# A change to a kernel

A Trainium2 kernel in raw Bass. Each change is traced through the code before it is run; then its result is given, and at the end why.

## The inputs

From the reference program:

~~~python
D_MODEL = 1024
BATCH = 1
SEQ = 256
DEPTH = 2
D_CONV_A = 512
CONV_A_WIDTH = 3
D_CONV_B = 512
CONV_B_WIDTH = 31
N_HEADS = 16
HEAD_DIM = 64
D_ATTN = N_HEADS * HEAD_DIM
BLOCK_Q = 128
N_GROUPS = 4
EXPERTS_PER_GROUP = 8
N_EXPERTS = N_GROUPS * EXPERTS_PER_GROUP
TOP_K = 2
D_EXPERT = 512
ROW_CHUNK = 256
LN_EPS = 1e-5
DEEPNORM_ALPHA = (2 * DEPTH) ** 0.25
DEEPNORM_BETA = (8 * DEPTH) ** -0.25
N_EVEN = (DEPTH + 1) // 2
N_ODD = DEPTH // 2
D_IN_EVEN = 3 * D_CONV_A + 2 * D_CONV_B
D_MIX_EVEN = D_CONV_A + D_CONV_B
RMS_EPS = 1e-6
ROPE_THETA = 500000.0
SSD_HEAD_DIM = 64
SSD_D_INNER = D_MODEL
SSD_HEADS = SSD_D_INNER // SSD_HEAD_DIM
SSD_GROUPS = 4
SSD_D_STATE = 128
SSD_CONV = 4
SSD_CHUNK = 256
SSD_CONV_DIM = SSD_D_INNER + 2 * SSD_GROUPS * SSD_D_STATE
DIL_PAIRS = ((128, 1), (512, 4), (2048, 16))
DIL_HEAD_DIM = 64
DIL_HEADS_PER_GROUP = 8
DIL_HEADS = DIL_HEADS_PER_GROUP * len(DIL_PAIRS)
DIL_QKV = DIL_HEADS * DIL_HEAD_DIM
MOBA_HEAD_DIM = 64
def setup_inputs(seed=0):
    out = dict(first_inputs(seed))
    for name, value in second_inputs(seed + 1).items():
        if name != "x":
            out[name + "_2"] = value
    return out
def setup_inputs(seed=0):
    import zlib
    import numpy as np
    out = dict(_drawn_inputs(seed))
    spreads = {}
    factors = {'even_conv_b_bias': 3.97,
     'even_norm_b_b': 7.411,
     'router_group_b': 8.0,
     'router_expert_b': 6.291,
     'even_conv_b_2': 6.188,
     'even_q_norm_2': 8.0,
     'even_k_norm_2': 8.0,
     'odd_norm_w_2': 5.751,
     'odd_q_norm_2': 8.0,
     'odd_k_norm_2': 8.0}
    for name, (base, spread) in spreads.items():
        noise = np.random.default_rng([zlib.crc32(name.encode()), seed]).standard_normal(out[name].shape)
        drawn = base * np.exp(spread * noise) if base else spread * noise
        out[name] = jnp.asarray(drawn.astype(out[name].dtype))
    for name, factor in factors.items():
        out[name] = (out[name] * factor).astype(out[name].dtype)
    return out
~~~

## The kernel

This version passes the check below. Parts that the changes do not touch are left out, as marked.

~~~python
from contextlib import ExitStack
import numpy as np
import concourse.bass as bass
from concourse import mybir
F32 = mybir.dt.float32
I32 = mybir.dt.int32
ALU = mybir.AluOpType
ACT = mybir.ActivationFunctionType
AX = mybir.AxisListType.X
P = 128
TOK = 256
D = 1024
KT = D // P
ALPHA = 4 ** 0.25
LN_EPS, RMS_EPS = 1e-5, 1e-6
# ... lines 16 to 32 left out
HEAD_COLS = 384
# ... lines 34 to 37 left out
ARENA = 15800
STAGE_CHUNKS = [7, QUAD_CHUNKS * QUADS, 8, QUAD_CHUNKS * QUADS, 19, 10]
BASE = [sum(STAGE_CHUNKS[:n]) for n in range(len(STAGE_CHUNKS))]
CONV, MOE0, STICK, MOE1, SSD, MOBA = range(6)
# ... lines 42 to 98 left out
def build(nc, a, out, first=0, last=5):
    on = range(first, last + 1)
# ... lines 101 to 111 left out
    with ctx:
# ... lines 113 to 115 left out
        def sem(name):
            if name not in sems:
                sems[name] = ctx.enter_context(nc.semaphore(name))
            return sems[name]
# ... lines 120 to 126 left out
        arena = sb("arena", ARENA)
        ps = ctx.enter_context(nc.psum_tensor("ps", [P, 8, 512], F32))
# ... lines 129 to 142 left out
        ident, ones = C("ident"), C("ones")
# ... lines 144 to 158 left out
        gate = sm(2, "p (t n) -> p t n", t=2)
# ... lines 160 to 231 left out
        yg = r(D)
# ... lines 233 to 235 left out
        back = root_w[:, 2 * P:2 * P + TOK]
# ... lines 237 to 239 left out
        sk_v = r(2 * D, "p (t c) -> p t c", t=2)
        sk_z, sk_l, sk_sp, sk_a = (
            r(4 * HEAD_COLS, "p (b h c) -> p b h c", b=2, h=2) for _ in range(4))
        xa = arena[:, 0:16 * TOK].rearrange("p (m t) -> p m t", m=16)
        mixT12 = arena[:, 0:12 * TOK].rearrange("p (k t) -> p k t", k=12)
        r = Region(4096)
        ss_z = r(2 * D, "p (t c) -> p t c", t=2)
        ss_pad = r(2 * 4 * (TOK + 3), "p (b m t) -> p b m t", b=2, m=4)
        ss_x = r(2 * D, "p (t c) -> p t c", t=2)
# ... lines 249 to 251 left out
        ss_y = r(2 * D, "p (t c) -> p t c", t=2)
        ss_s = r(400)
        dt_v = [ss_s[:, 32 * n:32 * n + 32].rearrange("p (t h) -> p t h", t=2) for n in range(8)]
        ss_ss = ss_s[:, 256:264]
        at_v = arena[:, 2048:3072].rearrange("p (t c) -> p t c", t=2)
        at_pT = arena[:, 3072:3072 + 2 * HEAD_COLS].rearrange("p (h c) -> p h c", h=2)
        def sq_words(n):
            at = 0 if n == 0 and SSD in on else 4096
            return arena[:, at:at + D]
        def rope_words(n):
            at = D + (0 if n == 0 and SSD in on else 4096)
            return arena[:, at:at + 512].rearrange("p (n t h j) -> p n t h j", n=4, t=2, h=8)
        r = Region(6144)
        at_qk = r(2 * D, "p (t c) -> p t c", t=2)
        r = Region(6144 + 2 * 4 * (TOK + 3))
        at_qkT = r(KT * TOK, "p (k t) -> p k t", k=KT)
        at_o_words = r(4 * D)
        at_oT = at_o_words[:, 0:3 * D].rearrange("p (g k t) -> p g k t", g=3, k=4)
        at_g4 = at_o_words[:, 3 * D:4 * D].rearrange("p (k t) -> p k t", k=4)
        at_g5 = at_o_words[:, 2 * D:4 * D].rearrange("p (k t) -> p k t", k=8)
        at_p = ln_w[:, 0:2 * HEAD_COLS].rearrange("p (h c) -> p h c", h=2)
        at_sm = ln_w[:, 2 * HEAD_COLS:4 * HEAD_COLS].rearrange("p (h c) -> p h c", h=2)
        at_stat = ln_w[:, 4 * HEAD_COLS:]
        at_h = at_qk
        junk = at_qkT.rearrange("p k t -> p (k t)").rearrange("p (t c) -> p t c", t=2)
        def stat(n0, n, **dims):
            return at_stat[:, n0:n0 + n].rearrange(
                "p (g t h) -> p g t h" if "g" in dims else "p (t h) -> p t h", **dims)
        head_v, head_y, head_w = (stat(32 * n, 32, g=2, t=2) for n in range(3))
        at_nmx = stat(96, 16, t=2)
        at_mx, at_den, at_wt = (stat(112 + 48 * n, 48, g=3, t=2) for n in range(3))
        at_em, at_ed = (stat(256 + 48 * n, 48, g=3, t=2) for n in range(2))
        at_lm, at_ls = stat(352, 16, t=2), stat(368, 16, t=2)
        def layer_no(stage):
            return sum(s in on for s in (MOE0, MOE1) if s <= stage)
        def g_no(n):
            return n if SSD in on else n - 3
        def taken(n):
            n = n if SSD in on else n + 3
            return (0, 3, 6, 10, 14)[n] - (0 if SSD in on else 10)
        def qk_turn(n):
            return f"qk{n if SSD in on else n + 3}"
# ... lines 294 to 298 left out
        def _(sp):
# ... lines 300 to 357 left out
            for t in range(2):
                sp.wait_ge(x_ready[t], len(on))
# ... lines 360 to 362 left out
        def _(pool):
            step = Steps(pool, "pool_step")
            def rotate(grp, gains):
                mul = ALU.mult
                for w in range(2):
# ... lines 368 to 376 left out
                    pool.wait_ge(sem("at_proj"), taken(grp) + w + 1)
# ... lines 378 to 396 left out
                    pool.sem_inc(sem("at_qk"), 1)
            pool.wait_ge(const_in, 32)
            for n, stage in enumerate(on):
                if stage <= MOE1:
# ... lines 401 to 406 left out
                    for k, v in enumerate((a[f"ln_{kind}_g"], a[f"ln_{kind}_b"])):
                        pool.dma_start(lnr[:, k, :], v[stage // 2:stage // 2 + 1, :]
                                       .broadcast_to([P, D])).then_inc(ln_in, 16)
                if stage == STICK:
                    for pr in range(SB_PAIRS):
                        sp = sk_sp[:, pr % 2]
                        pool.wait_ge(sem("sk_sp"), pr + 1)
                        pool.tensor_tensor(sp, sp, C("stick_mul").unsqueeze(1)
                                           .broadcast_to([P, 2, HEAD_COLS]), ALU.mult)\
                            .then_inc(sem("sk_spm"), 1)
                gains = Q("qk4") if stage == SSD else Q("qk5")
                if stage == SSD:
# ... lines 419 to 424 left out
                    pool.wait_ge(sem("ss_rstd"), 1)
                    pool.tensor_tensor(y4, y4, ss_ss.unsqueeze(2).broadcast_to([P, 8, 256]),
# ... lines 427 to 429 left out
                if stage == MOBA:
                    rotate(g_no(3), gains)
                    rotate(g_no(4), gains)
        @block.tensor
        def _(pe):
            def transposes(name, src, ready=lambda t, kk: None, tiles=(0, 1)):
                for b in range(2 * tiles[0], 2 * tiles[-1] + 2):
                    t, kk = b // 2, b % 2
                    ready(t, kk)
                    for j in range(4):
                        k = 4 * kk + j
                        ins = pe.transpose(bank(b)[:, j * P:(j + 1) * P],
                                           src[:, t, k * P:(k + 1) * P], ident)
# ... lines 443 to 445 left out
            def normed(stage):
                def ready(t, kk):
                    if kk == 0 and stage != first:
                        pe.wait_ge(sem("x_half"), 2 * (stage - first - 1) + t + 1)
                    elif stage != first or kk == 0:
# ... lines 451 to 466 left out
                        ins = pe.matmul(bank(b0 + t), xT[:, k, t * P:(t + 1) * P], w[:, k, :],
                                        start=(k == 0), stop=(k == KT - 1))
                ins.then_inc(chunk_done, 1)
            def residual(scale, tiles=(0, 1)):
                for t in tiles:
# ... lines 472 to 493 stand in the diff
                    for t in range(2):
                        before(c, t)
                        output_tile(g0, n_chunks, mixT, scale, c, t)
            def conv_mixers():
                g = base[CONV]
# ... lines 499 to 525 left out
                output_tile(g + 5, 2, cv_mixT, C("alpha"), 0, 0, True)
# ... lines 527 to 531 left out
                output_tile(g + 5, 2, cv_mixT, C("alpha"), 0, 1, True)
                pe.wait_ge(sem("cv_mixed"), 4)
                output(g + 5, 2, cv_mixT, C("alpha"), 1)
            def moe_round(tag, rnd, chunk, arrived, peeled, place):
# ... lines 536 to 550 left out
                def quad(i, chunk_at):
                    def spin(b):
                        if not isinstance(i, int):
                            for _ in range(SPINS):
                                pe.matmul(ps[:, b, 0:TOK], ident, x[:, 0, 0:TOK],
                                          start=True, stop=True, skip_group_check=True)
                    def up(e):
                        if e >= 2:
                            pe.wait_ge(s("hidden_turned"), i * QUAD + (n2 * QUAD + e - 1))
                        for half in range(2):
# ... lines 561 to 565 left out
                            for k in range(4):
                                for q in range(QUAD):
                                    ins = pe.matmul(
# ... lines 569 to 574 left out
                                        skip_group_check=True)
                            ins.then_inc(chunk, 1)
                            spin(6)
                    def turn_hidden(e):
                        pe.wait_ge(s("hidden"), i * QUAD + (n2 * QUAD + e + 1))
                        pe.transpose(ps[:, 4 + e % 2, 0:P], hid[:, e % 2, :],
                                     ident).then_inc(s("turning"), 1)
# ... lines 582 to 598 left out
                    for k in range(4):
                        arrived(pe, i, 2 * QUAD + k)
                        w = chunk_at(2 * QUAD + k)
                        for n in range(2):
                            for e in range(QUAD):
                                ins = pe.matmul(ps[e * SLOTS:(e + 1) * SLOTS, 6 + n, :],
# ... lines 605 to 607 left out
                                                skip_group_check=True)
# ... lines 609 to 623 left out
            def experts(stage, layer):
                no, name = layer_no(stage), f"x{stage}"
# ... lines 626 to 632 left out
                def logits(t):
                    pe.wait_ge(sem("lgT_moved"), 2 * (no - 1) + t + 1)
# ... lines 635 to 645 left out
                pe.wait_ge(sem("chosen"), no)
# ... lines 647 to 671 left out
                with pe.If(n > SLOTS):
                    pe.sem_inc(sem(f"m{layer}_more_chunk"), 1)
# ... lines 674 to 682 left out
                    pe.sem_inc(sem(f"m{layer}_more_over"), 1)
            def stick_breaking():
# ... lines 685 to 722 left out
                def later(pr):
# ... lines 724 to 726 left out
                    for hh in range(2):
                        b, m = 2 + hh, sk_sp[:, pr % 2, hh, :]
                        pe.matmul(ps[:, b, 0:TOK], C("from_on"), m[:, 0:TOK], start=True,
                                  stop=False, skip_group_check=True)
                        pe.matmul(ps[:, b, P:TOK], ones, m[:, TOK:HEAD_COLS], start=False,
                                  stop=True, skip_group_check=True)
# ... lines 733 to 735 left out
                def mix(pr):
# ... lines 737 to 740 left out
                    for first_tile in (True, False):
                        for hh in range(2):
                            h, w = 2 * pr + hh, sk_a[:, pr % 2, hh, :]
                            o = ps[64 * hh:64 * hh + 64, 4 + pr % 2, 0:TOK]
                            if first_tile:
                                pe.matmul(o, sk_v[:, 0, h * 64:(h + 1) * 64], w[:, 0:TOK],
                                          start=True, stop=False, skip_group_check=True)
                            else:
                                ins = pe.matmul(o[:, P:], sk_v[:, 1, h * 64:(h + 1) * 64],
                                                w[:, TOK:HEAD_COLS], start=False, stop=True,
                                                skip_group_check=True)
                    ins.then_inc(sem("sk_o"), 1)
                z(0)
                for n in range(SB_PAIRS + 2):
# ... lines 755 to 760 left out
                    if n == SB_PAIRS:
                        pe.wait_ge(sem("sk_z"), SB_PAIRS)
                        pe.wait_ge(sem("sk_oT"), 4)
                        output_tile(g + 6, 2, sk_mixT, C("alpha"), 0, 0)
                    if n == SB_PAIRS + 1:
                        pe.wait_ge(sem("sk_d"), SB_PAIRS)
                        output_tile(g + 6, 2, sk_mixT, C("alpha"), 0, 1)
# ... lines 768 to 772 left out
                output(g + 6, 2, sk_mixT, C("alpha"), 1)
            projected = [0]
            holder = {}
            def half(kind, g, part, b):
                if part == 0:
                    if b in holder:
                        pe.wait_ge(sem("at_proj"), holder[b])
                    projected[0] += 1
                    holder[b] = projected[0]
                    arrive(pe, g)
                w = slot8[slot(g)]
                if kind == "gate":
# ... lines 785 to 787 left out
                                            w[:, k, m * P:(m + 1) * P], xT[:, k, :],
                                            start=(k == 0), stop=(k == KT - 1))
                else:
                    for k in range(KT):
                        ins = pe.matmul(bank(b + part), xT[:, k, part * P:(part + 1) * P],
                                        w[:, k, :], start=(k == 0), stop=(k == KT - 1))
                if part == 1:
                    ins.then_inc(chunk_done, 1)
# ... lines 796 to 806 stand in the diff
                pe.wait_ge(sem("at_proj"), projected[0])
                transposes(qk_turn(grp), at_qk)
                wait_T(qk_turn(grp))
                units = [(kind, g, part) for kind, g in ahead for part in range(2)]
                def fill():
                    if units:
                        half(*units.pop(0), 0)
                    elif extra:
                        extra.pop(0)()
                def scores(pr):
# ... lines 817 to 819 left out
                    for hh in range(2):
                        h = 2 * pr + hh
                        p0, b = 64 * hh, 2 + hh
# ... lines 823 to 828 left out
                def turn_p(pr):
                    n = 4 * grp + pr
                    pe.wait_ge(sem("at_p"), 4 * (n + 1))
                    if n:
                        pe.wait_ge(sem("at_pT_moved"), 2 * n)
                    for hh in range(2):
                        for c in range(3):
                            ins = pe.transpose(ps[:, 4 + hh, c * P:(c + 1) * P],
                                               at_p[:, hh, c * P:(c + 1) * P], ident)
                    ins.then_inc(sem("at_turned"), 1)
                def mix(pr):
                    n = 4 * grp + pr
                    pe.wait_ge(sem("at_pT_moved"), 2 * (n + 1))
                    if grp and pr % 2 == 0:
                        pe.wait_ge(sem("at_o_moved"), 2 * grp - 1 + pr // 2)
                    b, c = 6 + pr // 2, (pr % 2) * TOK
                    for first_tile in (True, False):
                        for hh in range(2):
                            h, w = 2 * pr + hh, at_pT[:, hh, :]
                            o = ps[64 * hh:64 * hh + 64, b, c:c + TOK]
                            if first_tile:
                                pe.matmul(o, at_v[:, 0, h * 64:(h + 1) * 64], w[:, 0:TOK],
                                          start=True, stop=False, skip_group_check=True)
                            else:
                                ins = pe.matmul(o[:, P:], at_v[:, 1, h * 64:(h + 1) * 64],
                                                w[:, TOK:HEAD_COLS], start=False, stop=True,
                                                skip_group_check=True)
# ... lines 856 to 865 left out
            def ssd_dilated():
                g = base[SSD]
# ... lines 868 to 888 left out
                for u in range(4):
# ... lines 890 to 892 left out
                    for j in range(4):
                        ins = pe.transpose(bank(2 + u % 2)[:, j * P:(j + 1) * P],
                                           xa[:, 4 * (u % 2) + j, (u // 2) * P:(u // 2 + 1) * P],
                                           ident)
# ... lines 897 to 907 left out
                def run_sum(h):
# ... lines 909 to 911 left out
                    pe.matmul(o, av[:, 0, h:h + 1].broadcast_to([P, P]),
                              con[:, CONST["upto"][0]:CONST["ones"][1]], start=True, stop=False,
                              skip_group_check=True)
                    pe.matmul(ps[:, 4 + h % 2, P:TOK], av[:, 1, h:h + 1].broadcast_to([P, P]),
                              C("upto"), start=False, stop=True,
                              skip_group_check=True).then_inc(sem("ss_sum"), 1)
# ... lines 918 to 933 left out
                        half(*units.pop(0), 6)
                pe.wait_ge(sem("ss_y_taken"), 1)
                attention(0, [(kind, g + 9 + n) for n, kind in enumerate("qkv")])
                pe.wait_ge(sem("at_proj"), projected[0])
                pe.wait_ge(sem("ss_y"), 1)
# ... lines 939 to 959 stand in the diff
                           lambda t, kk: pe.wait_ge(sem(f"h_ready{t}"),
                                                    2 if first <= SSD else 1))
                wait_T("h5")
                for n, kind in enumerate(("q", "k", "v", "gate")):
                    for part in range(2):
                        half(kind, g + n, part, 4 + 2 * (n % 2))
                no = 1 if SSD in on else 0
                attention(g_no(3), [(kind, g + 4 + n) for n, kind in enumerate("qkv")])
                def first_weights():
# ... lines 969 to 983 stand in the diff
                   MOE1: lambda: experts(MOE1, 1), SSD: ssd_dilated, MOBA: block_attention}
            for stage in on:
                run[stage]()
        @block.scalar
        def _(act):
# ... lines 989 to 994 left out
            def move_T(name, dst, scale=1.0, banks=None):
                for b in banks or ((0, 2) if name[0] == "q" else (0, 1)):
                    act.wait_ge(transposed, 4 * turn[name] + b + 1)
                    kk = b % 2
                    act.activation(dst[:, 4 * kk:4 * kk + 4, (b // 2) * P:(b // 2 + 1) * P],
                                   bank(b).rearrange("p (k c) -> p k c", k=4), ACT.Copy,
                                   scale=scale).then_inc(moved_T, 1)
            def done(g):
                act.wait_ge(chunk_done, g + 1)
            def root(n, at=0):
# ... lines 1005 to 1008 left out
                act.activation(y, y, ACT.Exp, scale=-0.5).then_inc(sem("roots"), 1)
            def two_banks(b):
                return ps[:, b:b + 2, :]
            def conv_mixers():
# ... lines 1013 to 1016 left out
                for m in range(4):
                    for k in range(DIAG_TAPS):
                        at = m * CONV_B + VECTOR_TAPS + k
                        act.activation(cv_diag[:, m, k, :], ident, ACT.Copy,
                                       scale=taps[:, at:at + 1]).then_inc(sem("cv_diag"), 1)
# ... lines 1022 to 1025 left out
                act.activation(cv_a.rearrange("p (b m) t -> p b (m t)", b=2), two_banks(4),
                               ACT.Copy).then_inc(sem("cv_a_out"), 1)
# ... lines 1028 to 1031 left out
                for m in range(4):
                    act.activation(cv_mixT[:, 4 + m, :], cv_g[:, m, :], ACT.Silu,
                                   bias=Q("norm_b")[:, m:m + 1], scale=Q("norm_g")[:, m:m + 1])\
# ... lines 1035 to 1038 left out
            def moe_round(tag, rnd, chunk, first_chunk):
# ... lines 1040 to 1042 left out
                def move_xg(count):
                    act.wait_ge(s("gathered"), count)
                    act.activation(xg[:, 4:8, :], ps[:, 7, :].rearrange("p (k s) -> p k s", k=4),
                                   ACT.Copy).then_inc(s("xg_high"), 1)
                move_xg(n1 * 2 + 2)
                with act.Fori(0, QUADS) as i:
                    def move_hidden(e):
                        act.wait_ge(s("turning"), i * QUAD + (n2 * QUAD + e + 1))
                        act.activation(hidT[:, e, :], ps[:, 4 + e % 2, 0:P],
                                       ACT.Copy).then_inc(s("hidden_turned"), 1)
# ... lines 1053 to 1059 left out
                    act.activation(back, ps[:, 4, 0:TOK], ACT.Copy).then_inc(s("back_moved"), 1)
# ... lines 1061 to 1063 left out
                    act.activation(yg[:, 0:512], bank(6), ACT.Copy).then_inc(s("yg_moved"), 1)
            def experts(stage, layer):
                def move_lgT(t):
                    act.wait_ge(sem("routed"), 2 * (layer_no(stage) - 1) + t + 1)
                    act.activation(lgT[0:36, t * P:(t + 1) * P], ps[0:36, 6, t * P:(t + 1) * P],
                                   ACT.Copy).then_inc(sem("lgT_moved"), 1)
# ... lines 1070 to 1089 left out
            def stick_breaking():
# ... lines 1091 to 1115 left out
                for n in range(SB_PAIRS + 2):
                    if n < SB_PAIRS:
                        act.wait_ge(sem("sk_az"), n + 1)
                        step.run(act.activation(sk_l[:, n % 2], sk_l[:, n % 2], ACT.Exp,
                                                scale=-1.0))
# ... lines 1121 to 1131 left out
                    if n >= 2:
                        act.wait_ge(sem("sk_o"), n - 1)
                        act.activation(sk_mixT[:, n - 2, :], ps[:, 4 + n % 2, 0:TOK], ACT.Copy)\
# ... lines 1135 to 1137 left out
            def take(grp, kind, g, b=0):
                act.wait_ge(chunk_done, g + 1)
                if kind in "qk":
# ... lines 1141 to 1145 left out
                    ins = act.activation(at_qk[:, :, w:w + 512], two_banks(b), ACT.Copy)
                elif kind == "v":
                    if grp:
                        act.wait_ge(sem("at_mixed"), 4 * grp)
                    ins = act.activation(at_v, two_banks(b), ACT.Copy)
# ... lines 1151 to 1153 left out
                ins.then_inc(sem("at_proj"), 1)
            def gate_T(kind):
                return {"gate4": at_g4, "gate5": at_g5[:, 0:4], "gate6": at_g5[:, 4:8]}[kind]
            def head_root(grp, kind):
# ... lines 1158 to 1160 left out
                act.activation(head_y[:, w], head_y[:, w], ACT.Exp, scale=-0.5)\
                    .then_inc(sem("head_y"), 1)
            def attention(grp, out_g, ahead, between=lambda pr: None):
                move_T(qk_turn(grp), at_qkT, 0.125)
                def exps(pr):
                    n = 4 * grp + pr
                    act.wait_ge(sem("at_max"), n + 1)
                    if n:
                        act.wait_ge(sem("at_turned"), n)
                    for hh in range(2):
                        for t in range(2):
                            h = 2 * pr + hh
                            c = slice(0, P) if t == 0 else slice(P, HEAD_COLS)
                            act.activation(at_p[:, hh, c], at_sm[:, hh, c], ACT.Exp,
                                           bias=at_nmx[:, t, h:h + 1],
                                           accum_out=at_den[:, out_g, t, h:h + 1])\
                                .then_inc(sem("at_p"), 1)
                def move_pT(pr):
                    n = 4 * grp + pr
                    act.wait_ge(sem("at_turned"), n + 1)
                    if n:
                        act.wait_ge(sem("at_mixed"), n)
                    act.activation(at_pT[:, 0, :], ps[:, 4, 0:HEAD_COLS], ACT.Copy)\
                        .then_inc(sem("at_pT_moved"), 1)
                qk_ahead = len(ahead) == 3
                exps(0)
                move_pT(0)
                between(0)
                exps(1)
                take(grp + 1, *ahead[0])
                move_pT(1)
                between(1)
                exps(2)
                if qk_ahead:
                    head_root(grp + 1, "q")
                move_pT(2)
                exps(3)
                if qk_ahead:
                    take(grp + 1, *ahead[1])
                move_pT(3)
                if qk_ahead:
                    head_root(grp + 1, "k")
                    take(grp + 1, *ahead[2])
            def rms(stage):
                for t in range(2):
                    wait_x(act, stage, (t,))
                    act.activation(junk[:, t, :], x[:, t, :], ACT.Square,
                                   accum_out=mv[:, t, 0:1]).then_inc(sem("h_sq"), 1)
                root(2)
            def ssd_dilated():
                g = base[SSD]
                rms(SSD)
                act.wait_ge(sem("ss_dabs"), 1)
                step.run(act.activation(dt_v[2], dt_v[1], ACT.Exp, scale=-1.0))
# ... lines 1215 to 1218 left out
                for c in range(4):
                    done(g + c)
                    for m in range(4):
# ... lines 1222 to 1225 left out
                        act.activation(ss_pad[:, c % 2, m, 3:3 + TOK], src, ACT.Copy)\
                            .then_inc(sem("ss_taken"), 1)
                        act.activation(xa[:, k, :], src, ACT.Identity, bias=b[:, k:k + 1],
                                       scale=w[:, k, 3:4]).then_inc(sem("ss_taken"), 1)
# ... lines 1230 to 1238 left out
                for q in range(4):
                    act.wait_ge(sem("ss_bc"), q + 1)
                    act.activation(ss_cb[:, q, :], ps[:, 4 + q, 0:HEAD_COLS], ACT.Copy)\
# ... lines 1242 to 1250 left out
                def between(pr):
                    if pr == 0:
                        act.wait_ge(sem("ss_gated"), 2)
                        for t in range(2):
                            for q in range(4):
                                act.activation(ss_z[:, t, q * 256:(q + 1) * 256], ss_y[:, t, q * 256:(q + 1) * 256],
                                               ACT.Square,
                                               accum_out=ss_ss[:, 4 * t + q:4 * t + q + 1])\
                                    .then_inc(sem("ss_sq"), 1)
                        act.wait_ge(sem("ss_sq"), 8)
                    else:
                        root(8)
                attention(0, 0, [(kind, g + 9 + n) for n, kind in enumerate("qkv")], between)
                attention(1, 1, [(kind, g + 12 + n) for n, kind in enumerate("qkv")])
                attention(2, 2, [("gate4", g + 15)])
                roots_table()
                act.wait_ge(sem("at_em"), 1)
                act.activation(at_em, at_em, ACT.Exp).then_inc(sem("at_em_exp"), 1)
            def block_attention():
                g = base[MOBA]
                rms(MOBA)
                n = g_no(3)
                take(n, "q", g, 4)
                take(n, "k", g + 1, 6)
                head_root(n, "q")
                head_root(n, "k")
                take(n, "v", g + 2, 4)
                take(n, "gate5", g + 3, 6)
                roots_table()
                attention(n, 0, [(kind, g + 4 + c) for c, kind in enumerate("qkv")])
                attention(n + 1, 1, [("gate6", g + 7)])
            if first != CONV:
                act.wait_ge(const_in, 32)
            run = {CONV: conv_mixers, MOE0: lambda: experts(MOE0, 0), STICK: stick_breaking,
                   MOE1: lambda: experts(MOE1, 1), SSD: ssd_dilated, MOBA: block_attention}
            for stage in on:
                run[stage]()
        @block.vector
        def _(dve):
            step = Steps(dve, "dve_step")
# ... lines 1291 to 1294 left out
            def move_T(name, dst, banks=None, column=None):
                if banks is None:
                    banks = (1, 3) if name[0] == "q" else (2, 3)
                for b in banks:
# ... lines 1299 to 1304 left out
                    else:
                        f = column[:, 4 * kk:4 * kk + 4].unsqueeze(2).broadcast_to([P, 4, P])
# ... lines 1307 to 1314 left out
            def root_begin(o, i, scale, eps, at=0):
                v, y, w = root_parts(o, at)
                dve.tensor_scalar(v, i, scale, eps, mul, add).then_inc(sem("squares"), 1)
# ... lines 1318 to 1326 left out
            def inv_root(o, i, scale, eps):
                root_end(o, root_begin(o, i, scale, eps))
            def layer_norm(stage):
                rows = 32 * (stage - first + 1)
                begun = {}
                def arrived(t):
                    if stage in (MOE0, MOE1):
                        dve.wait_ge(sem("m_scattered"), 2 * QUADS * layer_no(stage) - 1 + t)
                    elif t == 0:
# ... lines 1336 to 1470 left out
            def experts(stage, layer):
                no = layer_no(stage)
                dve.memset(rankm[:, :, 32:], 0.0).then_inc(sem("padded"), 1)
                move_T(f"x{stage}", xT, banks=(3,))
                dve.wait_ge(sem("padded"), no)
                dve.wait_ge(sem("logits"), no)
# ... lines 1477 to 1483 left out
                dve.wait_ge(sem("exp_arg"), 2 * no - 1)
# ... lines 1485 to 1497 left out
                def spread(o, i):
                    return dve.tensor_tensor(o.rearrange("p t (g j) -> p t g j", g=4),
                                             g1h.unsqueeze(3).broadcast_to(four),
                                             i.unsqueeze(2).broadcast_to(four), mul)
                spread(s32, s8).then_inc(sem("chosen"), 1)
                dve.tensor_tensor(gap, top[:, 1, :, 0], top[:, 0, :, 0], sub)\
                    .then_inc(sem("exp_arg"), 1)
                dve.wait_ge(sem("exp_out"), 2 * no - 1)
                gt = gate[:, :, 0]
                step.run(dve.tensor_reduce(gt, ge, AX, add))
                dve.wait_ge(sem("chosen"), no)
                dve.wait_ge(sem("ranked"), no)
# ... lines 1510 to 1513 left out
                dve.wait_ge(sem("exp_out"), 2 * no)
# ... lines 1515 to 1524 left out
                dve.wait_ge(sem("totalled"), no)
# ... lines 1526 to 1544 left out
            def stick_breaking():
# ... lines 1546 to 1561 left out
                def logs(pr):
# ... lines 1563 to 1569 left out
                    dve.scalar_tensor_tensor(w, w, 0.0, C("stick_add").unsqueeze(1)
                                             .broadcast_to([P, 2, HEAD_COLS]), ALU.min, add)\
# ... lines 1572 to 1581 left out
            def rms_norm(no):
                dve.wait_ge(sem("h_sq"), 2 * no)
                inv_root(rstd[:, :, 0], mv[:, :, 0], 1.0 / D, RMS_EPS)
# ... lines 1585 to 1587 left out
            def mean_squares(grp, kind):
                w = int(kind == "k")
                dve.wait_ge(sem("at_sq"), 2 * grp + w + 1)
                if grp:
                    dve.wait_ge(sem("at_qk"), 2 * (grp - 1) + w + 1)
                step.run(dve.tensor_reduce(head_w[:, w].rearrange("p t h -> p (t h)"),
                                           sq_words(grp).rearrange("p (h d) -> p h d", d=64),
# ... lines 1595 to 1601 stand in the diff
                    dve.wait_ge(sem("at_scored"), n + 1)
                    if n:
                        dve.wait_ge(sem("at_p"), 4 * n)
                    dve.tensor_tensor(at_sm, ps[:, 2:4, 0:HEAD_COLS],
                                      mask.unsqueeze(1).broadcast_to([P, 2, HEAD_COLS]), add)\
                        .then_inc(sem("at_masked"), 1)
                    dve.wait_ge(sem("at_masked"), n + 1)
                    hs = slice(2 * pr, 2 * pr + 2)
                    mx = at_mx[:, out_g]
                    step.add(dve.tensor_reduce(mx[:, 0, hs], at_sm[:, :, 0:P], AX, ALU.max))
                    step.add(dve.tensor_reduce(mx[:, 1, hs], at_sm[:, :, P:], AX, ALU.max))
                    step.settle()
                    dve.tensor_scalar(at_nmx[:, :, hs], mx[:, :, hs], -1.0, None, mul)\
                        .then_inc(sem("at_max"), 1)
                def move_pT(pr):
                    n = 4 * grp + pr
                    dve.wait_ge(sem("at_turned"), n + 1)
                    if n:
                        dve.wait_ge(sem("at_mixed"), n)
                    dve.tensor_copy(at_pT[:, 1, :], ps[:, 5, 0:HEAD_COLS])\
                        .then_inc(sem("at_pT_moved"), 1)
                def move_o(b):
                    dve.wait_ge(sem("at_mixed"), 4 * grp + 2 * b + 2)
                    dve.tensor_copy(at_oT[:, out_g, 2 * b:2 * b + 2, :],
                                    bank(6 + b).rearrange("p (k t) -> p k t", k=2))\
                        .then_inc(sem("at_o_moved"), 1)
                masked(0)
# ... lines 1629 to 1639 stand in the diff
                if qk_ahead:
                    mean_squares(grp + 1, "k")
                last()
                move_o(1)
            def ssd_dilated():
                g = base[SSD]
# ... lines 1646 to 1651 left out
                step.run(dve.tensor_tensor(
                    d[0], ps[:, 0, 0:32].rearrange("p (t h) -> p t h", t=2),
                    Q("dt_b").unsqueeze(1).broadcast_to([P, 2, 16]), add))
# ... lines 1655 to 1658 left out
                dve.scalar_tensor_tensor(d[5], d[6], -1.0,
                                         d[4][:, 0:1, :].broadcast_to([P, 2, 16]), mul, mul)\
# ... lines 1661 to 1685 left out
                for t in range(2):
                    step.add(dve.tensor_tensor(
                        yh[t], xh[t], Q("d_skip").unsqueeze(2).broadcast_to(hd), mul))
                step.settle()
                for t in range(2):
                    step.add(dve.tensor_tensor(
                        xh[t], xh[t], d[6][:, t, :].unsqueeze(2).broadcast_to(hd), mul))
                step.settle()
                dve.sem_inc(sem("ss_xdt"), 1)
# ... lines 1695 to 1715 left out
                    if n in (6, 10):
                        mean_squares(0, "qk"[(n - 6) // 4])
                dve.wait_ge(sem("ss_yh"), SSD_HEADS)
                for t in range(2):
                    v = ss_y[:, t].rearrange("p (n c) -> p n c", n=2)
# ... lines 1721 to 1730 stand in the diff
                move_T("y4", mixT12, range(4), Q("ssd_norm"))
                attention(1, 1, add4[:, 1, :], True)
                attention(2, 2, add4[:, 2, :], False)
                mx3, den3, em3, ed3, wt3 = (v.rearrange("p g t h -> p g (t h)") for v in
                                            (at_mx, at_den, at_em, at_ed, at_wt))
                lm, ls = (v.rearrange("p t h -> p (t h)") for v in (at_lm, at_ls))
                step.run(dve.tensor_reduce(lm, mx3.rearrange("p g n -> p n g"), AX, ALU.max))
                dve.tensor_tensor(em3, mx3, lm.unsqueeze(1).broadcast_to([P, 3, 16]), sub)\
# ... lines 1739 to 1743 left out
                dve.tensor_tensor(wt3, em3, ls.unsqueeze(1).broadcast_to([P, 3, 16]), mul)\
                    .then_inc(sem("at_weighed"), 1)
                dve.wait_ge(sem("at_o_moved"), 6)
                for q in range(3):
                    o = at_oT[:, q].rearrange("p (b k) t -> p b (k t)", b=2)
                    dve.wait_ge(sem("at_wT"), q + 1)
                    dve.tensor_tensor(o, o, two_banks(6 if q == 1 else 4), mul)\
                        .then_inc(sem("at_wT_used"), 1)
                    dve.wait_ge(sem("at_wT_used"), q + 1)
                    if q:
                        step.run(dve.tensor_tensor(at_oT[:, 0], at_oT[:, 0], at_oT[:, q], add))
                dve.wait_ge(sem("at_proj"), 10)
                dve.tensor_tensor(mixT12[:, 8:12, :], at_oT[:, 0], at_g4, mul)\
                    .then_inc(sem("at_mixT"), 1)
                finish(SSD)
# ... lines 1759 to 1766 left out
            def block_attention():
                g = base[MOBA]
                two = SSD in on
                rms_norm(2 if two else 1)
                move_T("h5", xT, range(4), Q("norm5"))
                causal = C("att_add")[:, 3 * HEAD_COLS:]
                n, no = g_no(3), (1 if two else 0)
                mean_squares(n, "q")
                mean_squares(n, "k")
                def reciprocals(grp):
                    dve.wait_ge(sem("at_p"), 16 * (n + grp + 1))
                    dve.reciprocal(at_wt[:, grp], at_den[:, grp]).then_inc(sem("at_weighed"), 1)
                def mixed(grp):
                    o = at_oT[:, grp].rearrange("p (b k) t -> p b (k t)", b=2)
                    wT = (3 if two else 0) + grp + 1
                    dve.wait_ge(sem("at_o_moved"), 2 * (n + grp + 1))
                    dve.wait_ge(sem("at_wT"), wT)
                    dve.tensor_tensor(o, o, two_banks(4 * grp), mul).then_inc(sem("at_wT_used"), 1)
                    dve.wait_ge(sem("at_wT_used"), wT)
                    dve.wait_ge(sem("at_proj"), (10 if two else 0) + 4 * (grp + 1))
                    dve.tensor_tensor(mixT12[:, 4 * grp:4 * grp + 4, :], at_oT[:, grp],
# ... lines 1788 to 1794 stand in the diff
                dve.wait_ge(const_in, 32)
            run = {CONV: conv_mixers, MOE0: lambda: experts(MOE0, 0), STICK: stick_breaking,
                   MOE1: lambda: experts(MOE1, 1), SSD: ssd_dilated, MOBA: block_attention}
            if first != CONV:
                wait_x(dve, first)
            for stage in on:
# ... lines 1801 to 1808 left out
def streams(a):
# ... lines 1810 to 1812 left out
    down = down.reshape(2, QUADS, QUAD, 4, P, D).transpose(0, 1, 3, 4, 2, 5)
    return {
# ... lines 1815 to 1818 left out
        f"stream{SSD}": stream(a["even_w_in_2"][0], [1024, 1536, 2048, 2560, 0, 512] + qkv
# ... lines 1820 to 1824 left out
def small_params(a):
# ... lines 1826 to 1830 left out
    def row(v):
        return np.broadcast_to(v.reshape(1, -1), (P, v.size))
# ... lines 1833 to 1868 left out
~~~

## The check

Each version is built for the chip and then run in the instruction-level simulator with its race detector on. The run must end, and the outputs must be finite and agree with the reference within bounds. A version can fail by a data race, a semaphore race, a deadlock, NaN or inf, wrong values, a read of memory that it has not written, or a refusal by the build. The simulator fills memory that was never written with NaN and refuses most reads of bytes that still belong to an earlier tile.

## Change 1, to the kernel above

~~~diff
--- before.py
+++ after.py
@@ -472,22 +472,22 @@
                     for n in range(2):
                         pe.matmul(bank(2 * t + n), scale, x[:, t, n * 512:(n + 1) * 512],
                                   start=True, stop=False, skip_group_check=True)
-            def output_tile(g0, n_chunks, mixT, scale, c, t, seeded=False):
+            def output_tile(g0, n_chunks, mixT, scale, c, t, seeded=False, parts=(0, 1)):
                 if c == 0 and scale is not None and not seeded:
                     residual(scale, (t,))
                 if t == 0:
                     arrive(pe, g0 + c)
                 w = slot4[slot(g0 + c)]
-                for n in range(2):
+                for n in parts:
                     for k in range(4):
                         ins = pe.matmul(bank(2 * t + n), mixT[:, 4 * c + k, t * P:(t + 1) * P],
                                         w[:, k, n * 512:(n + 1) * 512],
                                         start=(scale is None and c == 0 and k == 0),
                                         stop=(c == n_chunks - 1 and k == 3),
                                         skip_group_check=True)
-                if t == 1:
+                if t == 1 and n == 1:
                     ins.then_inc(chunk_done, 1)
-                elif c == n_chunks - 1:
+                elif t == 0 and c == n_chunks - 1:
                     ins.then_inc(tile_out, 1)
             def output(g0, n_chunks, mixT, scale, first_chunk=0, before=lambda c, t: None):
                 for c in range(first_chunk, n_chunks):
@@ -796,11 +796,11 @@
             def weights_T(grp, b):
                 for pr in range(4):
                     for t in range(2):
-                        for hh in range(2):
-                            h, c = 2 * pr + hh, (pr % 2) * TOK + t * P
-                            ins = pe.matmul(ps[64 * hh:64 * hh + 64, b + pr // 2, c:c + P],
-                                            at_wt[:, grp, t, h:h + 1].broadcast_to([P, 64]),
-                                            ident, start=True, stop=True, skip_group_check=True)
+                        c = (pr % 2) * TOK + t * P
+                        two = at_wt[:, grp, t, 2 * pr:2 * pr + 2]
+                        ins = pe.matmul(ps[:, b + pr // 2, c:c + P],
+                                        two.unsqueeze(2).broadcast_to([P, 2, 64]), ident,
+                                        start=True, stop=True, skip_group_check=True)
                 ins.then_inc(sem("at_wT"), 1)
             def attention(grp, ahead, extra=None):
                 pe.wait_ge(sem("at_qk"), 2 * (grp + 1))
@@ -939,21 +939,22 @@
                 transposes("y4", ss_y)
                 wait_T("y4")
                 attention(1, [(kind, g + 12 + n) for n, kind in enumerate("qkv")])
-                attention(2, [("gate", g + 15)])
-                pe.wait_ge(sem("at_proj"), projected[0])
-                def before(c, t):
-                    if (c, t) == (1, 0):
-                        pe.wait_ge(sem("at_weighed"), 1)
-                        pe.wait_ge(sem("at_o_moved"), 6)
-                        pe.wait_ge(sem("at_pT_moved"), 24)
-                        weights_T(0, 4)
-                        weights_T(1, 6)
-                    elif (c, t) == (1, 1):
-                        pe.wait_ge(sem("at_wT_used"), 1)
-                        weights_T(2, 4)
-                    elif (c, t) == (2, 0):
-                        pe.wait_ge(sem("at_mixT"), 1)
-                output(g + 16, 3, mixT12, None, before=before)
+                def early(c):
+                    pe.wait_ge(sem("at_proj"), projected[0])
+                    output_tile(g + 16, 3, mixT12, None, c, 0)
+                attention(2, [("gate", g + 15)], [lambda: early(0), lambda: early(1)])
+                output_tile(g + 16, 3, mixT12, None, 0, 1)
+                pe.wait_ge(sem("at_weighed"), 1)
+                pe.wait_ge(sem("at_o_moved"), 6)
+                pe.wait_ge(sem("at_pT_moved"), 24)
+                weights_T(0, 4)
+                weights_T(1, 6)
+                output_tile(g + 16, 3, mixT12, None, 1, 1, parts=(0,))
+                pe.wait_ge(sem("at_wT_used"), 1)
+                weights_T(2, 4)
+                output_tile(g + 16, 3, mixT12, None, 1, 1, parts=(1,))
+                pe.wait_ge(sem("at_mixT"), 1)
+                output(g + 16, 3, mixT12, None, 2)
             def block_attention():
                 g = base[MOBA]
                 transposes("h5", at_h,
@@ -969,15 +970,16 @@
                     pe.wait_ge(sem("at_weighed"), no + 1)
                     pe.wait_ge(sem("at_proj"), projected[0])
                     weights_T(0, 0)
-                attention(g_no(4), [("gate", g + 7)], [first_weights])
+                def early():
+                    pe.wait_ge(sem("at_mixT"), no + 1)
+                    output_tile(g + 8, 2, mixT12, None, 0, 0)
+                attention(g_no(4), [("gate", g + 7)], [first_weights, early])
                 pe.wait_ge(sem("at_weighed"), no + 2)
                 pe.wait_ge(sem("at_pT_moved"), 8 * (g_no(4) + 1))
                 weights_T(1, 4)
-                pe.wait_ge(sem("at_mixT"), no + 1)
-                def before(c, t):
-                    if (c, t) == (1, 0):
-                        pe.wait_ge(sem("at_mixT"), no + 2)
-                output(g + 8, 2, mixT12, None, before=before)
+                output_tile(g + 8, 2, mixT12, None, 0, 1)
+                pe.wait_ge(sem("at_mixT"), no + 2)
+                output(g + 8, 2, mixT12, None, 1)
             if first != CONV:
                 pe.wait_ge(const_in, 32)
             run = {CONV: conv_mixers, MOE0: lambda: experts(MOE0, 0), STICK: stick_breaking,
@@ -1595,7 +1597,8 @@
                                            AX, add))
                 dve.tensor_scalar(head_v[:, w], head_w[:, w], 1.0 / 64, RMS_EPS, mul, add)\
                     .then_inc(sem("head_v"), 1)
-            def attention(grp, out_g, mask, qk_ahead, between=lambda: None, last=lambda: None):
+            def attention(grp, out_g, mask, qk_ahead, between=lambda pr: None,
+                          last=lambda: None):
                 move_T(qk_turn(grp), at_qkT)
                 def masked(pr):
                     n = 4 * grp + pr
@@ -1629,11 +1632,12 @@
                 move_pT(0)
                 masked(1)
                 move_pT(1)
-                between()
+                between(1)
                 masked(2)
                 if qk_ahead:
                     mean_squares(grp + 1, "q")
                 move_pT(2)
+                between(2)
                 masked(3)
                 move_o(0)
                 move_pT(3)
@@ -1721,10 +1725,11 @@
                     step.add(dve.tensor_tensor(v, two_banks(2 * t), v, add))
                 step.settle()
                 dve.sem_inc(sem("ss_y_taken"), 1)
-                def between():
-                    dve.wait_ge(sem("ss_sq"), 8)
-                    inv_root(ss_ss, ss_ss, 1.0 / 256, RMS_EPS)
-                    dve.sem_inc(sem("ss_rstd"), 1)
+                def between(pr):
+                    if pr == 1:
+                        dve.wait_ge(sem("ss_sq"), 8)
+                        inv_root(ss_ss, ss_ss, 1.0 / 256, RMS_EPS)
+                        dve.sem_inc(sem("ss_rstd"), 1)
                 add4 = C("att_add").rearrange("p (n c) -> p n c", n=4)
                 attention(0, 0, add4[:, 0, :], True, between)
                 dve.wait_ge(sem("at_qk"), 2)
@@ -1788,7 +1793,8 @@
                                       at_g5[:, 4 * grp:4 * grp + 4], mul)\
                         .then_inc(sem("at_mixT"), 1)
                 attention(n, 0, causal, True, last=lambda: reciprocals(0))
-                attention(n + 1, 1, causal, False, last=lambda: (mixed(0), reciprocals(1)))
+                attention(n + 1, 1, causal, False, lambda pr: mixed(0) if pr == 2 else None,
+                          lambda: reciprocals(1))
                 mixed(1)
                 finish(MOBA)
             if first != CONV:
~~~

### Trace

1. The hunks, in order.
- `output_tile` gains `parts`: bank `2*t+n` for n in `parts`; `chunk_done` now needs `t == 1 and n == 1`, `tile_out` needs `t == 0` and the last c.
- `weights_T`: two 64-row matmuls become one 128-row matmul from `at_wt[:, grp, t, 2pr:2pr+2]`; same banks b, b+1; `at_wT` once per call.
- PE `ssd_dilated`: chunks g+16 and g+17 for t=0 (banks 0, 1) move into `attention(2)` as extras; t=1 (banks 2, 3) is issued afterwards among the `weights_T` calls.
- PE `block_attention`: extra `early` (chunk g+8, t=0, banks 0, 1) follows `first_weights`.
- DVE `attention`: `between(pr)` is called with 1 and 2; SSD's `between` acts on 1; MOBA's second attention runs `mixed(0)` on 2, and `last` keeps `reciprocals(1)`.

2. Counts in `output_tile`. With default parts the last n is 1, so t=1 gives `chunk_done` and t=0 on the last c gives `tile_out`, as before. SSD c=1, t=1, `parts=(0,)` ends at n=0 and gives neither. `parts=(1,)` gives `chunk_done`. The order is gate g+15, then g+16 at (0,1), g+17 at (1,1), g+18 in `output(..., 2)`. `tile_out` comes only from (2,0). The totals and the order of chunks are unchanged.

3. Is every arrival waited for before its weights are read? `arrive` runs at t == 0: early(0) waits g+16, early(1) g+17, and `output(..., 2)` g+18. The t=1 tiles come later on the same queue. At early(1), g+16 is not yet released, so two slots must be held at once; the old order held one at a time. The slot count is in left-out lines. A ring of two is already enough, since g+15 is done by then, and the name `slot4[slot(g)]` indexes a ring. Nothing printed suggests a single slot.

4. `weights_T` arithmetic. Stationary `[P, 2, 64]` has K=128 and 128 columns; column m holds weight 2pr + m//64. With `ident`, out[m, c] = wt[c, 2pr + m//64]. The old pair wrote the same values to partitions 64hh..64hh+63. Output `ps[:, b + pr // 2, c:c+P]` is 128 columns in one bank; c is 0, 128, 256, 384. Every matmul has `start=True` and adds nothing later. The Trainium skill's PSUM page says `first_mm` clears bits and not data, so four such matmuls in a bank keep each other's data.

5. Is the operand legal? Zero-step stationary operands pass already: `at_wt[...].broadcast_to([P, 64])` and `broadcast_to([P, P])` in `run_sum`. New is the two-dimensional free part with steps (1, 0). The SBUF page allows an operand later element steps along the partition, and dim 0 is still one row per partition. Whether the builder compares ranks of stationary and output is not printed; a residual risk.

6. Banks in SSD's `attention(2)`. Scores use banks 2, 3, `turn_p` 4, 5, `mix` 6, 7, and the gate halves 0, 1. early(0) waits `at_proj` at `projected[0]` = 10, which ACT raises after reading gate from `two_banks(0)`. Then early(0) starts banks 0, 1 with `start` at k=0 and early(1) accumulates. No later printed access touches 0, 1 before `output(..., 2)`. Does PE write banks 2, 3 while DVE still reads scores? The last `mix` waits `at_pT_moved`, which follows `at_turned`, `at_p`, `at_max` and the masked read. This closes.

7. Data in SSD. c=0 and c=1 read `mixT12[:, 0:8]`, arena 0..2047, complete at `wait_T("y4")`. `at_v` starts at 2048, `at_pT` at 3072, and `sq_words` of later groups at 4096. So attention 2 does not overwrite them. c=2 reads `mixT12[:, 8:12]` only after `at_mixT` reaches 1.

8. The weights in SSD. Before `weights_T(0, 4)` and `(1, 6)` stand `at_weighed` 1, `at_o_moved` 6 and `at_pT_moved` 24. Before `weights_T(2, 4)` stands `at_wT_used` 1, given when DVE has read banks 4, 5 for q=0. The part between them writes bank 2 only. DVE needs `at_wT` 1, 2, 3 and no output tile, so no cycle forms.

9. MOBA, `mixed(0)` at `between(2)`. Besides `at_wT_used` for its own multiply, its waits are `at_o_moved` 2(n+1), finished in the prior attention; `at_wT` 4 with SSD, from `first_weights`; `at_proj` 14, from the first four takes. It reads banks 0, 1 and writes arena 0..1023. Apart from `mixT12` itself, MOBA's arena users start at 2048 and above (`at_v`, `at_pT`, 4096, 6144). It multiplies `at_oT[:, 0]`, while `move_o` of this attention writes `at_oT[:, 1]`. No overlap.

10. Does `early` collide with banks 0, 1? `first_weights` fills them, `mixed(0)` reads them and raises `at_mixT` to `no + 1`, and `early` waits that value before `start=True`. The last `weights_T(1, 4)` uses 4, 5, which `mixed(1)` reads through `two_banks(4 * grp)`. Tile (0,1) uses 2, 3 after the attention. Clean. c=1 waits `no + 2`.

11. Can `early` deadlock? DVE reaches `mixed(0)` only after `move_pT(2)`, so `turn_p(2)` must precede `early` on PE; and `first_weights` must precede `turn_p(3)`, because `masked(3)` now stands behind `mixed(0)`. The loop placing `fill()` is left out (856 to 865). Gate takes fills 1 and 2, `first_weights` fill 3, `early` fill 4.

12. Printed constraints on those fills from a qkv attention: `take(q)` stands before ACT's `move_pT(1)`, so fills 1 and 2 precede `mix(1)`; `take(k)` stands before `move_pT(3)`, so fills 3 and 4 precede `mix(3)`. `take(k)` follows `exps(3)`, so fill 5 follows `turn_p(2)`. One fill per pair satisfies all of this: fill 3 in pair 2 and fill 4 in pair 3, after `turn_p(2)`. Then `first_weights` needs only `at_proj` after `exps(1)`, and `early` comes when DVE can get past `move_pT(2)`. A layout with one extra fill up front and fills before `turn_p` would put `early` ahead of `turn_p(2)` and hang. The printed lines do not exclude it, but exactly two units plus two extras in both attentions fits four fills.

13. Signatures. SSD passes `between` fifth, now taking pr; MOBA's first call uses `last=`; the second passes both lambdas in order. The SSD call acts only on pr == 1, so `ss_rstd` is raised once. `reciprocals(1)` waits `at_p` for all exps of n+1, and `at_weighed` reaches `no + 2` as PE expects.

14. No fault is shown. The riskiest new access is `early` writing banks 0, 1 behind `mixed(0)`, closed by `pe.wait_ge(sem("at_mixT"), no + 1)`. The leftover risks are a hang from the unseen place of `fill()` and a refusal of the three-dimensional stationary operand. The forecast is a pass.

Verdict before the run: it passes the check (chance of passing: 80 in 100).

### Result

The version was refused by the build.

~~~text
AssertionError: matmul: the stationary operand (lhsT) lowers to [[4096, 128], [1, 2], [0, 64]], which must be a [K, M] pattern with exactly one free dimension (got 3 dims including the partition dim); slice or rearrange lhsT so its free dims merge (the compiler back end: "RHS AP can only have one free dimension")
  line 433, in build: @block.tensor
  line 988, in _: run[stage]()
  line 950, in ssd_dilated: weights_T(0, 4)
  line 801, in weights_T: ins = pe.matmul(ps[:, b + pr // 2, c:c + P],
~~~

## Trying a fix

The build refuses `weights_T(0, 4)`, called at line 950 and failing at line 801. `at_wt[:, grp, t, 2 * pr:2 * pr + 2]` widened to `[P, 2, 64]` lowers to a partition entry `[4096, 128]` and two free entries, `[1, 2]` and `[0, 64]`. Steps 1 and 0 cannot merge into one, and the stationary operand may have exactly one free dimension. Step 5 left this as a risk. The `two.unsqueeze(2)` line of the change set it off. The repair needs one weight per stationary operand, so one free entry `[0, 64]`: the former pair of 64-row matmuls supplies it. One 128-column operand would need a widened copy of the weights. The three SSD calls and two MOBA calls share this helper, and `run_sum` broadcasts a single column, so no other printed place needs mending.

~~~diff
--- before.py
+++ after.py
@@ -797,9 +797,9 @@
                 for pr in range(4):
                     for t in range(2):
-                        c = (pr % 2) * TOK + t * P
-                        two = at_wt[:, grp, t, 2 * pr:2 * pr + 2]
-                        ins = pe.matmul(ps[:, b + pr // 2, c:c + P],
-                                        two.unsqueeze(2).broadcast_to([P, 2, 64]), ident,
-                                        start=True, stop=True, skip_group_check=True)
+                        for hh in range(2):
+                            h, c = 2 * pr + hh, (pr % 2) * TOK + t * P
+                            ins = pe.matmul(ps[64 * hh:64 * hh + 64, b + pr // 2, c:c + P],
+                                            at_wt[:, grp, t, h:h + 1].broadcast_to([P, 64]),
+                                            ident, start=True, stop=True, skip_group_check=True)
                 ins.then_inc(sem("at_wT"), 1)
             def attention(grp, ahead, extra=None):
~~~

Each stationary operand now has one free dimension, the form that the starting kernel already built. The pair covers the same banks and values, and `at_wT` still rises once per call, on the last matmul. The early output tiles and `mixed(0)` stay moved. The refusal may have hidden a fault there: the left-out place of `fill()` could put `early` before `turn_p(2)`, or the weight ring could be too short. Both look unlikely, so a pass is expected. Chance of passing: 84 in 100.

The patched version passed the check.

The run confirms that one weight per stationary operand builds, and that the moved output tiles, `parts`, `early` and `mixed(0)` pass together; it was not run on a chip, and no run tested any one of those hunks without the others. The patch cures the fault for the check. It gives up the merged 128-row matmul, so `weights_T` again issues sixteen matmuls per call instead of eight. The forecast's two hidden risks were guesses at left-out lines; neither showed.

## Why change 1 failed

The deciding rule comes from the build's own message: a stationary operand is a [K, M] pattern whose free part must reduce to one dimension. Two free dimensions with counts above 1 merge only when one step of the outer equals the whole span of the inner, and 64 steps of 0 span nothing. Before the change each matmul took a single head's weight in `at_wt[:, grp, t, h:h + 1].broadcast_to([P, 64])`, and that kept these lines legal.

On a chip. The build refuses this version, so no program exists and nothing reaches a chip.

The trace in hindsight. Step 5 reached the right operand and noted the "two-dimensional free part with steps (1, 0)", then left it as a residual risk without testing whether the two dimensions merge. It leaned on the SBUF page's general statement about operands and on the one-free-dimension `broadcast_to([P, 64])` and `broadcast_to([P, P])` as precedents. It posed the risk as a comparison of ranks between stationary and output; the rule concerns the stationary operand alone. What could be worked out beforehand is that steps (1, 0) do not merge, and that the printed stationary operands of the passing kernel, such as `xT[:, k, t * P:(t + 1) * P]` and `w[:, k, m * P:(m + 1) * P]`, have one free dimension.

Step 14 named this refusal among the leftover risks and still forecast a pass. The hang weighed in step 12 did not occur: the patched version keeps both extras in SSD's `attention(2)` and in MOBA's second attention, and it passed. The arithmetic of step 4 holds but does not bear on legality.

To carry over. When two matmuls are merged by widening a broadcast stationary operand, write out its [step, count] list and check that the free dimensions merge into one; a step of 1 outside a step of 0 does not.
